# A change to a kernel

A Trainium2 kernel in raw Bass. Each change is traced through the code before it is run; then its result is given, and at the end why.

## The inputs

From the reference program:

~~~python
D_MODEL = 1024
BATCH = 1
SEQ = 512
DEPTH = 2
HEAD_DIM = 64
N_A_LAYERS = DEPTH // 2
N_B_LAYERS = DEPTH - N_A_LAYERS
MAIN_W = (3 * D_MODEL) // 4
DIFF_HEADS = MAIN_W // (2 * HEAD_DIM)
DIFF_W = DIFF_HEADS * 2 * HEAD_DIM
SB_HEADS = MAIN_W // HEAD_DIM
SB_W = SB_HEADS * HEAD_DIM
MEM_HEADS = 4
MEM_LEN = 256
MEM_W = D_MODEL - MAIN_W
MEM_HEAD_DIM = MEM_W // MEM_HEADS
MIX_W = DIFF_W + MEM_W
A_IN = 3 * DIFF_W + MEM_W + MIX_W
B_IN = SB_W + MEM_W + MIX_W
ROPE_DIM = HEAD_DIM // 4
ROPE_THETA = 500000.0
BLOCK = 128
EPS = 1e-6
CHUNK = 64
GM_WIDTH = 1024
GM_GROUPS = 4
GM_BLOCK = 128
MLA_HEADS = 8
MLA_NOPE = 128
MLA_ROPE = 64
MLA_VDIM = 128
MLA_QK_DIM = MLA_NOPE + MLA_ROPE
MLA_Q_RANK = 384
MLA_KV_RANK = 256
MLA_WIDTH = MLA_HEADS * MLA_VDIM
ROPE_THETA_2 = 10000.0
Q_BLOCK = 128
LRU_WIDTH = 1280
LRU_BLOCKS = 16
LRU_BW = LRU_WIDTH // LRU_BLOCKS
LRU_C = 8.0
CONV_W = 4
N_IN = sum(IN_SIZES)
_drawn_inputs = setup_inputs
def setup_inputs(seed=0):
    out = dict(first_inputs(seed))
    for name, value in second_inputs(seed + 1).items():
        if name != "x":
            out[name + "_2"] = value
    return out
def setup_inputs(seed=0):
    import zlib
    import numpy as np
    out = dict(_drawn_inputs(seed))
    spreads = {}
    factors = {'a_q_norm': 4.754,
     'a_k_norm': 4.111,
     'a_lambda_q1': 3.3,
     'a_lambda_k2': 8.0,
     'a_subln': 3.773,
     'kv_norm': 5.679,
     'b_norm': 5.498,
     'mem_norm': 8.0,
     'mem_q_norm': 8.0,
     'mem_k_norm': 8.0,
     'gm_ln_g_2': 40.288,
     'gm_ln_b_2': 42.424,
     'gm_bs_2': 36.8,
     'mla_q_norm_g_2': 23.371,
     'mla_kv_norm_g_2': 22.996,
     'lru_b_a_2': 64.0,
     'lru_b_x_2': 64.0,
     'post_norm_g_2': 23.032,
     'lru_conv_w_2': 4.9,
     'lru_conv_b_2': 8.0,
     'lru_w_a_2': 8.0,
     'lru_w_x_2': 8.0,
     'lru_lambda_2': 8.0,
     'w_proj_c_2': 4.444}
    for name, (base, spread) in spreads.items():
        noise = np.random.default_rng([zlib.crc32(name.encode()), seed]).standard_normal(out[name].shape)
        drawn = base * np.exp(spread * noise) if base else spread * noise
        out[name] = __import__('jax').numpy.asarray(drawn.astype(out[name].dtype))
    for name, factor in factors.items():
        out[name] = (out[name] * factor).astype(out[name].dtype)
    return out
~~~

## The kernel

This version passes the check below. Parts that the changes do not touch are left out, as marked.

~~~python
import math
import numpy as np
import concourse.bass as bass
from concourse import mybir
FP32 = mybir.dt.float32
INT32 = mybir.dt.int32
ACT = mybir.ActivationFunctionType
ALU = mybir.AluOpType
AX_X = mybir.AxisListType.X
P = 128
SEQ, DM = 512, 1024
KT = DM // P
TB = SEQ // P
HD = 64
MAIN = 768
MT = MAIN // P
# ... lines 17 to 21 left out
LH = 8
# ... lines 23 to 29 left out
RING = 6
# ... lines 31 to 80 left out
class Signals:
# ... lines 82 to 85 left out
    def sem(self, kind):
        if kind not in self.sems:
            self.sems[kind] = self.nc.alloc_semaphore(f"{self.section}_{kind}")
            self.counts[kind] = 0
        return self.sems[kind]
    def mark(self, kind, *keys):
        sem = self.sem(kind)
        self.counts[kind] += 1
        for key in keys:
            self.plan[key, self.section] = (kind, self.counts[kind])
        self.plan["total", self.section, kind] = self.counts[kind]
        return sem, 1
    def after(self, *key):
        if not self.rehearsed:
            return self.sem("rehearsal"), 1
        kind, count = self.rehearsed[key, self.section]
        return self.sem(kind), count
# ... lines 103 to 105 left out
def build(nc, stream, x_in, mem_in, pos_in, const_in, lru_in, first_in, layer_in, rows_in, ws_in, out, plans):
# ... lines 107 to 117 left out
    raw = sb("raw", [P, 2, SEQ])
    nrm = sb("nrm", [P, 2, SEQ])
    std = sb("std", [P, 2, SEQ])
    tmp = sb("tmp", [P, SEQ])
    gate = sb("gate", [P, 2, SEQ])
    small = sb("small", [P, 64])
    lam8 = sb("lam8", [P, 2, LT])
    arena = sb("arena", [P, 22528])
    def view(at, *shape):
        n = int(np.prod(shape))
        v = arena[:, at:at + n]
        if len(shape) == 2:
            v = v.rearrange("p (a n) -> p a n", a=shape[0])
        if len(shape) == 3:
            v = v.rearrange("p (a b n) -> p a b n", a=shape[0], b=shape[1])
        return v
    q1, k1, v1 = view(0, MT, SEQ), view(3072, MT, SEQ), view(6144, TB, MAIN)
# ... lines 135 to 141 stand in the diff
    bs = view(6656, 4 * P)
# ... lines 143 to 155 stand in the diff
        return fcol[:, FIRST_COLS[name] + i:FIRST_COLS[name] + i + 1]
    def lc(name, i=0):
        return lcol[:, LAYER_COLS[name] + i:LAYER_COLS[name] + i + 1]
    arrived = [nc.alloc_semaphore(f"slot_arrived{r}") for r in range(RING)]
# ... lines 160 to 166 left out
    first = Signals(nc, "first", plans["first"])
    layer = Signals(nc, "layer", plans["layer"])
    N_CONSTS = 5
    def leave(eng, S, n):
        for sem, total in S.totals():
            eng.wait_ge(sem, total)
        eng.sem_inc(section_left, 1)
# ... lines 174 to 179 stand in the diff
        return 2 if kind == "diff" else 1
    class Counts:
        def __init__(self):
            self.n = dict.fromkeys(("job", "sq", "norm", "turn", "head", "step", "map", "unit", "tile", "gate"), 0)
        def next(self, what):
            self.n[what] += 1
            return self.n[what] - 1
    def sp_program(sp):
# ... lines 188 to 190 left out
        sp.dma_start(tmp[:, :].bitcast(INT32), pos_in[0:1, :].partition_broadcast(P)).then_inc(consts_loaded, 16)
# ... lines 192 to 195 left out
        with sp.Fori(1, turns + 1) as g:
            for r in range(RING):
                src = stream[g * RING + r, :, :]
                sp.wait_ge(slots_used, g * RING + (r + 1 - RING))
                sp.dma_start(ring[:, r, :], src).then_inc(arrived[r], 16)
# ... lines 201 to 206 left out
    def pe_program(pe):
        released = [0]
        class Stream:
# ... lines 210 to 214 left out
            def need(self, name):
                p = self.at[name]
                if name not in self.seen:
                    self.seen.add(name)
                    count = 16 * (p // RING + 1)
                    pe.wait_ge(arrived[p % RING], count if self.l is None else self.l * (16 * NL // RING) + count)
            def finish(self, name):
                self.finish_at(self.at[name] + 1)
# ... lines 223 to 226 left out
        def mm(o, lhsT, rhs, start, stop):
            return nc.tensor.matmul(o, lhsT, rhs, start=start, stop=stop)
        def job(S, C, W, pairs, rows_=P, cols=SEQ):
            j = C.next("job")
            if j >= 2:
                pe.wait_ge(*S.after("read", j - 2))
            for n, (name, lhsT, rhs, key) in enumerate(pairs):
# ... lines 234 to 236 left out
                ins = mm(proj[j % 2][0:rows_, 0:cols], lhsT, rhs, n == 0, n == len(pairs) - 1)
                if n == 0 and released[0]:
                    ins.then_inc(slots_used, released[0])
                    released[0] = 0
            ins.then_inc(*S.mark("projected", ("job", j)))
            return j
        def full(S, C, W, name, src, key, cols=SEQ, release=True):
            s = W.slot(name)
            j = job(S, C, W, [(name, s[:, k * P:k * P + P], src[:, k, 0:cols], key(k) if key else None)
                           for k in range(KT)], cols=cols)
            if release:
                W.finish(name)
            return j
# ... lines 250 to 260 left out
        def squares(S, C, weights, n, cols=SEQ, between=None):
# ... lines 262 to 266 left out
            for i in range(n):
# ... lines 268 to 271 left out
                ins = mm(stat[:, 0:cols], weights, sq[:, t % 2, 0:cols], i == 0, i == n - 1)
                ins.then_inc(*S.mark("summed", ("sq_used", t), ("sums", m)))
        def turn(S, C, swap, n):
            m = C.next("turn")
            pe.wait_ge(*S.after("nrm", n))
            if m:
                pe.wait_ge(*S.after("turned_used", m - 1))
            mm(turned[:, :], swap, nrm[:, n % 2, :], True, True).then_inc(*S.mark("turned", ("turned", m)))
        def heads(S, C, W, jobs, rotate, cols=SEQ):
            n0 = C.n["head"]
            for i in range(len(jobs) + 2):
                if i < len(jobs):
                    jobs[i]()
                    C.next("head")
                if 1 <= i <= len(jobs):
                    squares(S, C, c("heads"), 1, cols)
                if i >= 2 and rotate:
# ... lines 289 to 336 stand in the diff
        pe.wait_ge(*S.after("lam_rows"))
        nc.tensor.matmul(ptp[:, 0:2], c("ones")[0:HD, :], small[0:HD, 8:10], start=True, stop=True)\
            .then_inc(*S.mark("lam_summed", ("lam_summed",)))
        squares(S, C, c("ones"), KT, MEM)
        for l in range(2):
            heads(S, C, W, [lambda i=i, l=l: full(S, C, W, f"mem{l}.k{i}", h, lambda k: ("h", f"mem{l}", k), MEM)
                            for i in range(2)], False, MEM)
            tokens(S, C, W, names(f"mem{l}.v", 2), h, lambda k: ("h", f"mem{l}", k), MEM, 2)
        for l, s in enumerate("ab"):
            squares(S, C, c("ones"), KT)
            src = h
            if s == "a":
# ... lines 349 to 351 left out
                tokens(S, C, W, names("a.v", 4), h, vkey, 512, TB)
                tokens(S, C, W, ["a.v4", "a.v5"], h, vkey, 256, TB)
            else:
                for n in names("b.k", MT):
                    full(S, C, W, n, h2, lambda k: ("h", "kv", k))
                tokens(S, C, W, names("b.v", 4), h2, lambda k: ("h", "kv", k), 512, TB)
                tokens(S, C, W, ["b.v4", "b.v5"], h2, lambda k: ("h", "kv", k), 256, TB)
                for n in names("b.q", MT):
                    full(S, C, W, n, h, lambda k: ("h", "b", k))
# ... lines 361 to 368 stand in the diff
                g = m * DH + t
                a, lo = g // 2, HD * (g % 2)
                return [(q1[lo:lo + HD, a, i * P:i * P + P], k1[lo:lo + HD, a, 0:n])], c("causal")
            def stick_ops(t, e, i, m, n):
                lo = HD * e
                return [(q1[lo:lo + HD, t, i * P:i * P + P], k1[lo:lo + HD, t, 0:n])], c("strict")
            def mem_ops(t, e, i, m, n, l=l):
                lo = HD * e
                return [(qm[lo:lo + HD, t, i * P:i * P + P], km[lo:lo + HD, l, t, :])], None
            if s == "a":
                attention(S, C, "diff", diff_ops, lambda t, e, kb: v1[:, kb, t * P:t * P + P], tile_end)
# ... lines 380 to 390 left out
        with pe.Fori(0, LAYERS) as l:
            S, C = layer, Counts()
            W = Stream(LAYER, NF, l)
# ... lines 394 to 418 left out
            for t in range(LH // 2 + 1):
# ... lines 420 to 422 left out
                if t:
                    turn(S, C, c("swap_b"), n0 + t - 1)
            for t in range(LH):
                up(12 + QR * t, QR, 0)
            for t in range(LH):
                up(36 + KVR * t, KVR, QR)
            W.finish("up6")
            pe.wait_ge(*S.after("heads_ready"))
            pe.wait_ge(*S.after("values_ready"))
            pe.wait_ge(*S.after("tails_ready"))
            def mla_ops(t, e, i, m, n):
# ... lines 434 to 441 stand in the diff
                    pairs = []
                    for k in range(blocks):
                        n = blocks * d + k
                        w = W.slot(f"{s}.proj{n // 8}")
                        pairs.append((f"{s}.proj{n // 8}", w[:, n % 8 * P:n % 8 * P + P], y[:, k, :], ("y", s, k)))
                    job(S, C, W, pairs)
                    after = [f"{s}.proj{blocks * (d + 1) // 8}", f"{s}.merge{d + 1}"] if d < KT - 1 else []
                    W.finish_at(min([W.at[n] for n in after] or [W.at[f"{s}.proj{blocks - 1}"] + 1]))
            out_and_merge("b", KT)
            for g in range(2):
                tokens(S, C, W, names("gv", 8)[4 * g:4 * g + 4], h, hkey, 512, TB)
# ... lines 453 to 469 stand in the diff
            for t in range(LT):
                mine = [n for n, (_, o) in enumerate(GATE_BLOCKS) if o == t]
                for g in range(2):
                    at = 2 * mine[0] + g * len(mine)
                    pairs = []
                    for k, n in enumerate(mine):
                        w = W.slot(f"lg{(at + k) // 8}")
                        pairs.append((f"lg{(at + k) // 8}", w[:, (at + k) % 8 * P:(at + k) % 8 * P + P], xc[:, GATE_BLOCKS[n][0], :],
# ... lines 478 to 490 left out
            for sem, _ in S.totals():
# ... lines 492 to 495 left out
    def act_program(act):
        def do(S, ins, kind, *keys_):
            ins.then_inc(*S.mark(kind, *keys_))
        def squares(S, C, srcs, scale, cols=SEQ):
            for src, key in srcs:
# ... lines 501 to 505 left out
                nc.scalar.activation(sq[:, t % 2, 0:cols], src, ACT.Square).then_inc(*S.mark("squared", ("sq", t)))
            root(S, C, scale, cols)
        def root(S, C, scale, cols=SEQ):
# ... lines 509 to 512 left out
            nc.scalar.activation(std[:, m % 2, 0:cols], stat[:, 0:cols], ACT.Sqrt, bias=small[:, 0:1], scale=scale)\
                .then_inc(*S.mark("rooted", ("std", m)))
        def heads(S, C, n, cols=SEQ):
            for i in range(n + 1):
                if i < n:
# ... lines 518 to 521 left out
                    nc.scalar.activation(raw[:, k % 2, 0:cols], proj[j % 2][:, 0:cols], ACT.Copy)\
                        .then_inc(*S.mark("raw_copied", ("raw", k)))
                    if t >= 2:
                        act.wait_ge(*S.after("sq_used", t - 2))
                    nc.scalar.activation(sq[:, t % 2, 0:cols], proj[j % 2][:, 0:cols], ACT.Square)\
                        .then_inc(*S.mark("squared", ("sq", t), ("read", j)))
                if i:
                    root(S, C, 1.0 / HD, cols)
        def take(S, C, dst, func=ACT.Copy, cols=SEQ, keys_=(), waits=(), **more):
            j = C.next("job")
            act.wait_ge(*S.after("job", j))
            for key in waits:
                act.wait_ge(*S.after(*key))
            nc.scalar.activation(dst, proj[j % 2][:, 0:cols], func, **more)\
                .then_inc(*S.mark("taken", ("read", j), *keys_))
        def take_gate(S, C, func):
            g = C.next("gate")
            take(S, C, gate[:, g % 2, :], func, keys_=[("gate", g)],
# ... lines 540 to 591 stand in the diff
        act.wait_ge(*S.after("angles"))
        nc.scalar.activation(rot[:, 0, :], rot[:, 0, :], ACT.Sin).then_inc(*S.mark("sines", ("cos",)))
        nc.scalar.activation(rot[:, 1, :], rot[:, 1, :], ACT.Sin).then_inc(*S.mark("sines", ("sin",)))
        act.wait_ge(*S.after("lam_summed"))
        nc.scalar.activation(small[:, 10:12], ptp[:, 0:2], ACT.Exp).then_inc(*S.mark("lam_exps", ("lam_exps",)))
        squares(S, C, [(memraw[:, k, :], None) for k in range(KT)], 1.0 / DM, MEM)
        for l in range(2):
            heads(S, C, 2, MEM)
            for b in range(2):
                take(S, C, vm[:, l, b, :], cols=MEM, keys_=[("vm", l, b)])
        for l, s in enumerate("ab"):
# ... lines 603 to 609 left out
            else:
# ... lines 611 to 614 left out
                for b in range(TB):
                    take(S, C, v1[:, b, 512:768], cols=256, keys_=[("values_ready", s)])
                for t in range(MT):
                    take(S, C, q1[:, t, :], keys_=[("bq", t)])
            heads(S, C, 2)
            def tile_end(t, tile, s=s):
                if s == "a" and t < MT:
                    k = C.next("sq")
                    act.wait_ge(*S.after("mix", tile))
                    if k >= 2:
# ... lines 625 to 633 stand in the diff
        leave(act, S, 1)
        act.wait_ge(section_open, 1)
        with act.Fori(0, LAYERS) as l:
            S, C = layer, Counts()
            act.dma_start(lcol[:, :], layer_in[l, :, :]).then_inc(cols_loaded, 16)
            act.dma_start(rot[:, :, :], lru_in).then_inc(cols_loaded, 16)
            squares(S, C, [(x[:, k, :], None) for k in range(KT)], 1.0 / DM)
            for n in range(QR + KVR):
                j, t = C.next("job"), C.next("sq")
                act.wait_ge(*S.after("job", j))
                nc.scalar.activation(craw[:, n, :], proj[j % 2][:, :], ACT.Copy)\
                    .then_inc(*S.mark("raw_copied", ("craw", n)))
                if t >= 2:
                    act.wait_ge(*S.after("sq_used", t - 2))
                nc.scalar.activation(sq[:, t % 2, :], proj[j % 2][:, :], ACT.Square)\
                    .then_inc(*S.mark("squared", ("sq", t), ("read", j)))
                if n in (QR - 1, QR + KVR - 1):
                    root(S, C, 1.0 / (P * (QR if n == QR - 1 else KVR)))
            def take_head():
                k = C.next("head")
                take(S, C, nrm[:, k % 2, :], keys_=[("nrm", k)], waits=[("nrm_used", k - 2)] if k >= 2 else [])
            take_head()
            for g in range(2):
                for b in range(TB):
                    take(S, C, v2[:, b, g * 512:g * 512 + 512], keys_=[("values_ready",)])
            for t in range(LH // 2):
                take_head()
            for t in range(LH):
# ... lines 662 to 668 stand in the diff
                    C.next("job")
            act.wait_ge(*S.after("unit", LH - 1))
            act.dma_start(rows, rows_in[l, :, :, :]).then_inc(rows_loaded, 16)
            act.dma_start(ws, ws_in[l, :, 0:4, :]).then_inc(rows_loaded, 16)
            act.dma_start(bs, ws_in[l, :, 4:8, :].rearrange("p a n -> p (a n)")).then_inc(rows_loaded, 16)
            out_and_merge()
            for g in range(2):
                for b in range(TB):
                    take(S, C, v2[:, b, g * 512:g * 512 + 512], keys_=[("gv_raw", b, g)])
            for b in range(TB):
                act.wait_ge(*S.after("gv_var", b))
                nc.scalar.activation(small[:, 34 + 4 * b:35 + 4 * b], small[:, 33 + 4 * b:34 + 4 * b], ACT.Sqrt,
                                     bias=small[:, 0:1]).then_inc(*S.mark("gv_root", ("gv_std", b)))
            for d in range(KT):
                take(S, C, raw[:, d % 2, :], keys_=[("u", d)], waits=[("u_used", d - 2)] if d >= 2 else [])
# ... lines 684 to 686 left out
            for t in range(LT):
                take(S, C, xpad[:, t % 2, 3:3 + SEQ], keys_=[("xraw", t)],
                     waits=[("xraw_used", t - 2)] if t >= 2 else [])
            act.wait_ge(cols_loaded, 32)
            lam = lcol[:, LAYER_COLS["lam"]:LAYER_COLS["lam"] + LT]
            nc.scalar.activation(lam8[:, 0, :], lam, ACT.Abs).then_inc(*S.mark("rates", ("rate0",)))
            act.wait_ge(*S.after("rate0"))
            nc.scalar.activation(lam8[:, 0, :], lam8[:, 0, :], ACT.Exp, scale=-1.0).then_inc(*S.mark("rates", ("rate1",)))
            act.wait_ge(*S.after("rate1"))
            nc.scalar.activation(lam8[:, 0, :], lam8[:, 0, :], ACT.Ln, bias=1.0).then_inc(*S.mark("rates", ("rate2",)))
            act.wait_ge(*S.after("rates"))
            for t in range(LT):
# ... lines 699 to 701 left out
                take(S, C, r, ACT.Sigmoid, keys_=[("r", t)], waits=w, bias=lc("b_a", t))
                take(S, C, ig, ACT.Sigmoid, keys_=[("ig", t)], bias=lc("b_x", t))
                act.wait_ge(*S.after("r", t))
                nc.scalar.activation(m, r, ACT.Exp, scale=lam8[:, 1, t:t + 1]).then_inc(*S.mark("decay", ("a2", t)))
                nc.scalar.activation(a, r, ACT.Exp, scale=lam8[:, 0, t:t + 1]).then_inc(*S.mark("decay", ("a", t)))
                act.wait_ge(*S.after("rest", t))
                nc.scalar.activation(m, m, ACT.Sqrt).then_inc(*S.mark("decay", ("mult", t)))
# ... lines 709 to 711 left out
            for d in range(KT):
                j, t = C.next("job"), C.next("sq")
                act.wait_ge(*S.after("job", j))
                nc.scalar.activation(h[:, d, :], proj[j % 2][:, :], ACT.Copy)\
                    .then_inc(*S.mark("raw_copied", ("wo", d)))
                if t >= 2 and d >= 2:
                    act.wait_ge(*S.after("sq_used", t - 2))
                nc.scalar.activation(sq[:, t % 2, :], proj[j % 2][:, :], ACT.Square)\
                    .then_inc(*S.mark("squared", ("sq", t), ("read", j)))
# ... lines 721 to 723 left out
    def dve_program(dve):
        chain = [0]
        def link(S, ins, *keys_):
            chain[0] += 1
            ins.then_inc(*S.mark("vector", ("v", chain[0]), *keys_))
            dve.wait_ge(*S.after("v", chain[0]))
        step = link
        def inverse(S, C, cols=SEQ):
# ... lines 732 to 738 left out
        def norm_in(S, C, dst, src, gain, tag, inv=None, cols=SEQ, war=True):
# ... lines 740 to 750 left out
        def rotate(S, C, n, dst, *keys_):
            m = C.next("turn")
            t = nrm[:, n % 2, :]
            dve.wait_ge(*S.after("turned", m))
            link(S, nc.vector.tensor_tensor(tmp[:, :], turned[:, :], rot[:, 1, :], ALU.mult), ("turned_used", m))
            link(S, nc.vector.tensor_tensor(t, t, rot[:, 0, :], ALU.mult))
            step(S, nc.vector.tensor_tensor(dst, t, tmp[:, :], ALU.add), ("nrm_used", n), *keys_)
        def heads(S, C, dsts, gains, rotated, ready, cols=SEQ):
            n0 = C.n["head"]
            for i in range(len(dsts) + 1):
                if i < len(dsts):
# ... lines 762 to 764 left out
                    dve.wait_ge(*S.after("raw", n))
                    dst = nrm[:, n % 2, 0:cols] if rotated else dsts[i]
                    step(S, scaled(dst, raw[:, n % 2, 0:cols], gains[i], s),
                         ("raw_used", n), ("std_used", m), ("nrm", n), *([] if rotated else ready))
                if i and rotated:
# ... lines 770 to 812 stand in the diff
                    if m:
                        link(S, nc.vector.tensor_tensor(r, r, small[:, 12:13], ALU.mult))
                        step(S, nc.vector.scalar_tensor_tensor(out=prob(s, 0)[:, 0:n], in0=prob(s, 1)[:, 0:n],
                                                               scalar=r, in1=prob(s, 0)[:, 0:n], op0=ALU.mult,
                                                               op1=ALU.add), ("prob", s))
                    elif maps(kind) == 2:
                        link(S, nc.vector.tensor_scalar(prob(s, 0)[:, 0:n], prob(s, 0)[:, 0:n], r, None, ALU.mult))
# ... lines 820 to 841 stand in the diff
        c1 = 6.28125
        c2 = 0.0019350051879882812
        c3 = 2 * math.pi - c1 - c2
        magic = 12582912.0
        ang = nrm[:, 0, :]
        link(S, nc.vector.tensor_copy(raw[:, 0, :], tmp[:, :].bitcast(INT32)))
        link(S, nc.vector.tensor_scalar(ang, raw[:, 0, :], c("freq", 1), None, ALU.mult))
# ... lines 849 to 875 left out
        for l, s in enumerate("ab"):
            if s == "a":
                norm_in(S, C, h, x, lambda k: fc("a_norm", k), ("a",))
                heads(S, C, [q1[:, t, :] for t in range(MT)] + [k1[:, t, :] for t in range(MT)],
                      [fc("a_q")] * MT + [fc("a_k")] * MT, True, [("qk_ready", s)])
                C.n["job"] += 2 * TB
            else:
                inv = norm_in(S, C, h2, x, lambda k: fc("kv_norm", k), ("kv",), war=False)
# ... lines 884 to 897 stand in the diff
                attention(S, C, "stick", lambda t, tile: gated(S, C, y[:, t, :], tile, ("y", "b", t)))
            attention(S, C, "mem", lambda t, tile: gated(S, C, y[:, MT + t, :], tile, ("y", s, MT + t)))
            for k in range(KT):
                j = C.next("job")
                dve.wait_ge(*S.after("job", j))
                step(S, nc.vector.tensor_tensor(x[:, k, :], x[:, k, :], proj[j % 2][:, :], ALU.add),
                     ("read", j), ("x", s, k))
        leave(dve, S, 2)
        dve.wait_ge(section_open, 1)
        with dve.Fori(0, LAYERS) as l:
# ... lines 908 to 911 left out
            for n in range(QR + KVR):
                C.next("job")
                if n in (QR - 1, QR + KVR - 1):
                    m, sd = inverse(S, C)
                    for k in (range(QR) if n == QR - 1 else range(QR, QR + KVR)):
                        dve.wait_ge(*S.after("craw", k))
                        gain = lc("cq", k) if k < QR else lc("ckv", k - QR)
                        step(S, scaled(craw[:, k, :], craw[:, k, :], gain, sd), ("c", k), ("std_used", m))
# ... lines 920 to 922 left out
            rotate(S, C, n, kr, ("tails_ready",))
            C.n["job"] += 2 * TB
            for t in range(LH // 2):
# ... lines 926 to 932 stand in the diff
                    C.next("job")
                    g, j = C.next("gate"), C.next("job")
                    dve.wait_ge(*S.after("gate", g))
                    dve.wait_ge(*S.after("job", j))
                    if s == "b":
                        step(S, nc.vector.tensor_tensor(merged[:, d, :], proj[j % 2][:, :], gate[:, g % 2, :], ALU.mult),
                             ("read", j), ("gate_used", g), ("merged", d))
                    else:
                        link(S, nc.vector.tensor_tensor(tmp[:, :], proj[j % 2][:, :], gate[:, g % 2, :], ALU.mult),
# ... lines 942 to 948 left out
            for b in range(TB):
                bn = small[:, 50:62].rearrange("p (a n) -> p a n", a=2)
                for g in range(2):
                    dve.wait_ge(*S.after("gv_raw", b, g))
                    link(S, nc.vector.bn_stats(bn[:, g, :], v2[:, b, g * 512:g * 512 + 512]))
                link(S, nc.vector.bn_aggr(small[:, 32 + 4 * b:34 + 4 * b], small[:, 50:62]), ("gv_var", b))
            for b in range(TB):
                dve.wait_ge(*S.after("gv_std", b))
                sd = small[:, 34 + 4 * b:35 + 4 * b]
                link(S, nc.vector.reciprocal(sd, sd))
                v = v2[:, b, :]
                link(S, nc.vector.tensor_scalar(v, v, small[:, 32 + 4 * b:33 + 4 * b], sd, ALU.subtract, ALU.mult))
                link(S, nc.vector.tensor_tensor(v, v, rows[:, 0, :], ALU.mult))
# ... lines 962 to 972 stand in the diff
            out_and_merge("a")
            link(S, nc.vector.memset(xpad[:, :, 0:3], 0.0), ("xpad_zero",))
            for t in range(LT):
                C.next("job")
                dve.wait_ge(*S.after("xraw", t))
                src, dst = xpad[:, t % 2, :], xc[:, t, :]
                link(S, nc.vector.tensor_scalar(dst, src[:, 0:SEQ], lc("conv", t), lc("conv_b", t), ALU.mult, ALU.add))
                for k in range(1, 4):
                    link(S, nc.vector.scalar_tensor_tensor(out=dst, in0=src[:, k:k + SEQ], scalar=lc("conv", LT * k + t),
# ... lines 982 to 990 left out
            for t in range(LT):
# ... lines 992 to 997 left out
                dve.wait_ge(*S.after("mult", t))
                link(S, nc.vector.tensor_tensor(ig, ig, m, ALU.mult))
                link(S, nc.vector.tensor_tensor_scan(y[:, t, :], a, ig, 0.0, ALU.mult, ALU.add), ("state", t))
            for t in range(LT):
                C.next("job")
                g = C.next("gate")
                dve.wait_ge(*S.after("gate", g))
# ... lines 1005 to 1015 left out
    with nc.Block() as block:
        @block.sync
        def _(sp):
            sp_program(sp)
        @block.tensor
        def _(pe):
            pe_program(pe)
        @block.scalar
        def _(act):
            act_program(act)
        @block.vector
        def _(dve):
# ... lines 1028 to 1067 left out
def lay_out(a):
# ... lines 1069 to 1091 left out
    for l in range(LAYERS):
        f = {}
        u, v, za, cq, ckv, kr, zb, xc, zc, ga, gb, gc = np.split(a["w_in_2"][l], np.cumsum(sizes)[:-1], axis=1)
# ... lines 1095 to 1105 left out
        put(f, "zb", full_tiles(zb))
# ... lines 1107 to 1157 left out
    for _ in range(2):
# ... lines 1159 to 1163 left out
~~~

## The check

Each version is built for the chip and then run in the instruction-level simulator with its race detector on. The run must end, and the outputs must be finite and agree with the reference within bounds. A version can fail by a data race, a semaphore race, a deadlock, NaN or inf, wrong values, a read of memory that it has not written, or a refusal by the build. The simulator fills memory that was never written with NaN and refuses most reads of bytes that still belong to an earlier tile.

## Change 1, to the kernel above

~~~diff
--- before.py
+++ after.py
@@ -135,7 +135,7 @@
     km, vm = view(9216, 2, 2, MEM), view(10240, 2, 2, MEM)
     qm = view(11264, 2, SEQ)
     h2, memraw = view(12288, KT, SEQ), view(12288, KT, MEM)
-    prob1 = view(16384, 4, SEQ)
+    prob1 = h
     pt = view(18432, 2, TB * SEQ)
     merged, qn = view(0, KT, SEQ), view(0, LH, SEQ)
     kn, rows, ws, lru = view(4096, LH, SEQ), view(4096, 2, DM), view(6144, 4, P), view(4096, 8, SEQ)
@@ -143,13 +143,15 @@
     v2, qr, xc = view(8192, TB, DM), view(12288, 4, SEQ), view(8192, LT, SEQ)
     kr = view(14336, SEQ)
     craw, xpad = view(14848, QR + KVR, SEQ), view(14848, 2, 1024)
-    prob2 = view(17408, 2, SEQ)
+    prob2 = view(14848, 4, SEQ)
     def bank(name):
         return nc.alloc_psum_tensor(name, [P, SEQ], FP32)
     proj = [bank("proj0"), bank("proj1")]
     stat, turned = bank("stat"), bank("turned")
     score = [bank("score0"), bank("score1")]
     ptp, mix = bank("ptp"), bank("mix")
+    scores4 = score + proj
+    ptps = [ptp, turned]
     def c(name, n=P):
         return const[:, CONST_COLS[name]:CONST_COLS[name] + n]
     def fc(name, i=0):
@@ -174,6 +176,27 @@
     def tiles_of(kind):
         return {"diff": [[u] for u in range(DH)], "stick": [[2 * t, 2 * t + 1] for t in range(MT)],
                 "mem": [[2 * t, 2 * t + 1] for t in range(2)], "mla": [[u] for u in range(LH)]}[kind]
+    def steps_of(kind):
+        return [(t, e, i) for t, hs in enumerate(tiles_of(kind)) for e in range(len(hs)) for i in range(TB)]
+    def lead(kind):
+        return 1 if kind == "diff" else 3
+    def run(kind, ahead, now, after_tile):
+        steps = steps_of(kind)
+        done = None
+        for z in range(-max(d for _, d in ahead), len(steps)):
+            for f, d in ahead:
+                if 0 <= z + d < len(steps):
+                    f(z + d, *steps[z + d])
+            if z < 0:
+                continue
+            t, e, i = steps[z]
+            now(z, t, e, i)
+            if done is not None:
+                after_tile(*done)
+                done = None
+            if i == TB - 1 and e == len(tiles_of(kind)[t]) - 1:
+                done = (t,)
+        after_tile(*done)
     def keys(kind, i):
         return MEM if kind == "mem" else P * (i + 1)
     def maps(kind):
@@ -289,48 +312,58 @@
                     turn(S, C, c("swap_a"), n0 + i - 2)
         def attention(S, C, kind, score_ops, value, after_tile):
             width = P if kind in ("diff", "mla") else HD
-            steps = [(t, e, i) for t, hs in enumerate(tiles_of(kind)) for e in range(len(hs)) for i in range(TB)]
-            def scores(t, e, i):
+            b0, s0, tile0 = C.n["map"], C.n["step"], C.n["tile"]
+            for j in (1, 2):
+                pe.wait_ge(*S.after("read", C.n["job"] - j))
+            if C.n["turn"]:
+                pe.wait_ge(*S.after("turned_used", C.n["turn"] - 1))
+            def scores(z, t, e, i):
                 for m in range(maps(kind)):
                     b = C.next("map")
-                    if b >= 2:
-                        pe.wait_ge(*S.after("score_used", b - 2))
+                    if b >= 4:
+                        pe.wait_ge(*S.after("score_used", b - 4))
                     n = keys(kind, i)
-                    o = score[b % 2]
+                    o = scores4[b % 4]
                     ops, mask = score_ops(t, e, i, m, n)
-                    for z, (lhsT, rhs) in enumerate(ops):
-                        ins = mm(o[:, 0:n], lhsT, rhs, z == 0, z == len(ops) - 1 and mask is None)
+                    for y_, (lhsT, rhs) in enumerate(ops):
+                        ins = mm(o[:, 0:n], lhsT, rhs, y_ == 0, y_ == len(ops) - 1 and mask is None)
                     if mask is not None:
                         ins = mm(o[:, n - P:n], c("ident"), mask, False, True)
                     ins.then_inc(*S.mark("scored", ("score", b)))
-            scores(*steps[0])
-            for z, (t, e, i) in enumerate(steps):
-                if z + 1 < len(steps):
-                    scores(*steps[z + 1])
+            def now(z, t, e, i):
                 s = C.next("step")
                 pe.wait_ge(*S.after("prob", s))
-                if s:
-                    pe.wait_ge(*S.after("pt", s - 1))
-                src = (prob1[:, 2 * (s % 2), :] if S is first else prob2[:, s % 2, :])
+                if s >= 2:
+                    pe.wait_ge(*S.after("pt", s - 2))
+                src = prob1[:, 2 * (s % 4), :] if S is first else prob2[:, s % 4, :]
                 for kb in range(keys(kind, i) // P):
-                    ins = nc.tensor.transpose(ptp[:, kb * P:kb * P + P], src[:, kb * P:kb * P + P], c("ident"))
+                    ins = nc.tensor.transpose(ptps[s % 2][:, kb * P:kb * P + P], src[:, kb * P:kb * P + P],
+                                              c("ident"))
                 ins.then_inc(*S.mark("transposed", ("ptp", s)))
                 if i == TB - 1:
-                    u = C.next("unit")
-                    tile = C.n["tile"]
-                    pe.wait_ge(*S.after("pt", s))
-                    if e == 0 and tile:
-                        pe.wait_ge(*S.after("mix_used", tile - 1))
-                    nk = keys(kind, TB - 1) // P
-                    o = mix[HD * e:HD * e + width, :]
-                    for kb in range(nk):
-                        q0 = 0 if kind == "mem" else kb * P
-                        ins = mm(o[:, q0:SEQ], value(t, e, kb), pt[:, u % 2, kb * SEQ + q0:kb * SEQ + SEQ],
-                                 kb == 0, kb == nk - 1)
-                    ins.then_inc(*S.mark("mixed", ("unit", u), ("mix", tile)))
-                    if e == len(tiles_of(kind)[t]) - 1:
-                        C.next("tile")
-                        after_tile(t)
+                    late.append((t, e, s))
+                elif late and i == 0:
+                    mixing(*late.pop())
+            late = []
+            def mixing(t, e, s):
+                u = C.next("unit")
+                tile = tile0 + t
+                pe.wait_ge(*S.after("pt", s))
+                if e == 0 and tile:
+                    pe.wait_ge(*S.after("mix_used", tile - 1))
+                nk = keys(kind, TB - 1) // P
+                o = mix[HD * e:HD * e + width, :]
+                for kb in range(nk):
+                    q0 = 0 if kind == "mem" else kb * P
+                    ins = mm(o[:, q0:SEQ], value(t, e, kb), pt[:, u % 2, kb * SEQ + q0:kb * SEQ + SEQ],
+                             kb == 0, kb == nk - 1)
+                ins.then_inc(*S.mark("mixed", ("unit", u), ("mix", tile)))
+            def tile_done(t):
+                if late:
+                    mixing(*late.pop())
+                C.next("tile")
+                after_tile(t)
+            run(kind, [(scores, lead(kind))], now, tile_done)
         S, C = first, Counts()
         W = Stream(FIRST, 0, None)
         pe.wait_ge(consts_loaded, 16 * N_CONSTS)
@@ -361,8 +394,9 @@
             heads(S, C, W, [lambda n=n: full(S, C, W, n, h, lambda k: ("h", s, k)) for n in names(s + ".qm", 2)], False)
             pe.wait_ge(*S.after("heads_ready", s))
             pe.wait_ge(*S.after("values_ready", s))
+            for t in range(KT):
+                full(S, C, W, f"{s}.gate{t}", h, None)
             def tile_end(t, s=s):
-                full(S, C, W, f"{s}.gate{t}", h, None)
                 if s == "a" and t < MT:
                     squares(S, C, c("ones"), 1)
             def diff_ops(t, e, i, m, n):
@@ -434,8 +468,9 @@
                 lo = HD * (t % 2)
                 return [(qn[:, t, i * P:i * P + P], kn[:, t, 0:n]),
                         (qr[lo:lo + HD, t // 2, i * P:i * P + P], kr[lo:lo + HD, 0:n])], c("chunk")
-            attention(S, C, "mla", mla_ops, lambda t, e, kb: v2[:, kb, t * P:t * P + P],
-                      lambda t: full(S, C, W, f"zb{t}", h, None))
+            for t in range(LH):
+                full(S, C, W, f"zb{t}", h, None)
+            attention(S, C, "mla", mla_ops, lambda t, e, kb: v2[:, kb, t * P:t * P + P], lambda t: None)
             def out_and_merge(s, blocks):
                 for d in range(KT):
                     full(S, C, W, f"{s}.merge{d}", h, None, release=False)
@@ -453,17 +488,17 @@
             for d in range(KT):
                 full(S, C, W, f"u{d}", h, None)
                 full(S, C, W, f"za{d}", h, None)
-                b = C.next("map")
-                pe.wait_ge(*S.after("score_used", b - 2))
+                if d >= 2:
+                    pe.wait_ge(*S.after("mixed_used", d - 2))
                 if d == 0:
                     pe.wait_ge(*S.after("ws"))
                 for n in range(TB):
                     if d == 0:
                         pe.wait_ge(*S.after("gv", n))
-                    o = score[b % 2][:, n * P:n * P + P]
+                    o = score[d % 2][:, n * P:n * P + P]
                     mm(o, v2[:, n, d * P:d * P + P], ws[:, d // 2, :], True, False)
                     ins = mm(o, c("ones")[0:1, :], bs[0:1, d // 2 * P:d // 2 * P + P], False, True)
-                ins.then_inc(*S.mark("scored", ("score", b)))
+                ins.then_inc(*S.mark("scored", ("mixed_tokens", d)))
             out_and_merge("a", KT)
             for t in range(LT):
                 full(S, C, W, f"xc{t}", h, None)
@@ -540,52 +575,52 @@
                  waits=[("gate_used", g - 2)] if g >= 2 else [])
         def attention(S, C, kind, after_tile):
             scale = (P + HD) ** -0.5 if kind == "mla" else HD ** -0.5
-            steps = [(t, e, i) for t, hs in enumerate(tiles_of(kind)) for e in range(len(hs)) for i in range(TB)]
-            s_next = [C.n["step"]]
+            s0, b0 = C.n["step"], C.n["map"]
             def prob(s, m):
-                return prob1[:, 2 * (s % 2) + m, :] if S is first else prob2[:, s % 2, :]
-            def probs(t, e, i):
-                s = s_next[0]
-                s_next[0] += 1
-                n = keys(kind, i)
+                return prob1[:, 2 * (s % 4) + m, :] if S is first else prob2[:, s % 4, :]
+            def free(s):
+                if s >= 4:
+                    act.wait_ge(*S.after("ptp", s - 4))
+            def logs(z, t, e, i):
+                s, b = s0 + z, b0 + z
+                w = prob(s, 0)[:, 0:keys(kind, i)]
+                free(s)
+                act.wait_ge(*S.after("score", b))
+                nc.scalar.activation(w, scores4[b % 4][:, 0:keys(kind, i)], ACT.Abs, scale=scale)\
+                    .then_inc(*S.mark("stick_abs", ("abs", b)))
+                act.wait_ge(*S.after("abs", b))
+                nc.scalar.activation(w, w, ACT.Exp, scale=-1.0).then_inc(*S.mark("stick_abs", ("eabs", b)))
+                act.wait_ge(*S.after("eabs", b))
+                nc.scalar.activation(w, w, ACT.Ln, bias=1.0).then_inc(*S.mark("stick_ln", ("ln", b)))
+            def last_exp(z, t, e, i):
+                s, b = s0 + z, b0 + z
+                act.wait_ge(*S.after("stick_log", b))
+                nc.scalar.activation(prob(s, 0)[:, 0:keys(kind, i)], prob(s, 1)[:, 0:keys(kind, i)], ACT.Exp)\
+                    .then_inc(*S.mark("exps", ("prob", s), ("exp", b)))
+            def exps(z, t, e, i):
+                s, n = s0 + z, keys(kind, i)
+                free(s)
                 for m in range(maps(kind)):
-                    b = C.next("map")
-                    if s >= 2:
-                        act.wait_ge(*S.after("ptp", s - 2))
-                    if kind == "stick":
-                        act.wait_ge(*S.after("score", b))
-                        w = prob(s, 0)[:, 0:n]
-                        nc.scalar.activation(w, score[b % 2][:, 0:n], ACT.Abs, scale=scale)\
-                            .then_inc(*S.mark("stick_abs", ("abs", b)))
-                        act.wait_ge(*S.after("abs", b))
-                        nc.scalar.activation(w, w, ACT.Exp, scale=-1.0).then_inc(*S.mark("stick_abs", ("eabs", b)))
-                        act.wait_ge(*S.after("eabs", b))
-                        nc.scalar.activation(w, w, ACT.Ln, bias=1.0).then_inc(*S.mark("stick_ln", ("ln", b)))
-                        act.wait_ge(*S.after("stick_log", b))
-                        nc.scalar.activation(w, prob(s, 1)[:, 0:n], ACT.Exp)\
-                            .then_inc(*S.mark("exps", ("prob", s), ("exp", b)))
-                    else:
-                        act.wait_ge(*S.after("max", b))
-                        nc.scalar.activation(prob(s, m)[:, 0:n], score[b % 2][:, 0:n], ACT.Exp,
-                                             bias=small[:, 16 + b % 4:17 + b % 4], scale=scale,
-                                             accum_out=small[:, 20 + b % 4:21 + b % 4])\
-                            .then_inc(*S.mark("exps", ("exp", b), ("score_used", b)))
-            probs(*steps[0])
-            for z, (t, e, i) in enumerate(steps):
-                if z + 1 < len(steps):
-                    probs(*steps[z + 1])
+                    b = b0 + z * maps(kind) + m
+                    act.wait_ge(*S.after("max", b))
+                    nc.scalar.activation(prob(s, m)[:, 0:n], scores4[b % 4][:, 0:n], ACT.Exp,
+                                         bias=small[:, 16 + b % 4:17 + b % 4], scale=scale,
+                                         accum_out=small[:, 20 + b % 4:21 + b % 4])\
+                        .then_inc(*S.mark("exps", ("exp", b), ("score_used", b)))
+            def now(z, t, e, i):
                 s, u = C.next("step"), C.n["unit"]
                 act.wait_ge(*S.after("ptp", s))
                 if i == 0 and u >= 2:
                     act.wait_ge(*S.after("unit", u - 2))
                 nk = keys(kind, i) // P
                 dst = pt[:, u % 2, :].rearrange("p (k q) -> p k q", k=TB)[:, 0:nk, i * P:i * P + P]
-                nc.scalar.activation(dst, ptp[:, 0:nk * P].rearrange("p (k q) -> p k q", k=nk), ACT.Copy)\
+                nc.scalar.activation(dst, ptps[s % 2][:, 0:nk * P].rearrange("p (k q) -> p k q", k=nk), ACT.Copy)\
                     .then_inc(*S.mark("pt_copied", ("pt", s)))
                 if i == TB - 1:
                     C.next("unit")
-                    if e == len(tiles_of(kind)[t]) - 1:
-                        after_tile(t, C.next("tile"))
+            ahead = [(last_exp, 1), (logs, 3)] if kind == "stick" else [(exps, 1 if kind == "diff" else 2)]
+            run(kind, ahead, now, lambda t: after_tile(t, C.next("tile")))
+            C.n["map"] += maps(kind) * len(steps_of(kind))
         S, C = first, Counts()
         act.wait_ge(consts_loaded, 16 * N_CONSTS)
         act.wait_ge(*S.after("eps"))
@@ -625,9 +660,9 @@
                         act.wait_ge(*S.after("sq_used", k - 2))
                     nc.scalar.activation(sq[:, k % 2, :], mix[:, :], ACT.Square)\
                         .then_inc(*S.mark("squared", ("sq", k)))
-                take_gate(S, C, ACT.Silu)
-                if s == "a" and t < MT:
                     root(S, C, 1.0 / P)
+            for t in range(KT):
+                take(S, C, y[:, t, :], ACT.Silu, keys_=[("silu", s, t)], waits=[("x", "a", KT - 1)] if s == "b" else [])
             attention(S, C, "diff" if s == "a" else "stick", tile_end)
             attention(S, C, "mem", lambda t, tile: tile_end(MT + t, tile))
             C.n["job"] += KT
@@ -662,7 +697,9 @@
                 take(S, C, qn[:, t, :])
             for t in range(LH):
                 take(S, C, kn[:, t, :], keys_=[("heads_ready",)])
-            attention(S, C, "mla", lambda t, tile: take_gate(S, C, ACT.Silu))
+            for t in range(LH):
+                take(S, C, y[:, t, :], ACT.Silu, keys_=[("silu", "b", t)])
+            attention(S, C, "mla", lambda t, tile: None)
             def out_and_merge():
                 for d in range(KT):
                     take_gate(S, C, ACT.Sigmoid)
@@ -770,43 +807,34 @@
                     rotate(S, C, n0 + i - 1, dsts[i - 1], *ready)
         def attention(S, C, kind, finish):
             scale = (P + HD) ** -0.5 if kind == "mla" else HD ** -0.5
-            steps = [(t, e, i) for t, hs in enumerate(tiles_of(kind)) for e in range(len(hs)) for i in range(TB)]
-            s_next = [C.n["step"]]
+            s0, b0 = C.n["step"], C.n["map"]
             def prob(s, m):
-                return prob1[:, 2 * (s % 2) + m, :] if S is first else prob2[:, s % 2, :]
-            def heads_of(t, e, i):
-                s = s_next[0]
-                s_next[0] += 1
-                n = keys(kind, i)
+                return prob1[:, 2 * (s % 4) + m, :] if S is first else prob2[:, s % 4, :]
+            def sticks(z_, t, e, i):
+                s, b, n = s0 + z_, b0 + z_, keys(kind, i)
+                z = scores4[b % 4][:, 0:n]
+                w, run_ = prob(s, 1)[:, 0:n], prob(s, 0)[:, 0:n]
+                if s >= 4:
+                    dve.wait_ge(*S.after("prob", s - 4))
+                dve.wait_ge(*S.after("ln", b))
+                link(S, nc.vector.tensor_scalar(w, z, scale, 0.0, ALU.mult, ALU.max))
+                link(S, nc.vector.tensor_tensor_scan(w[:, ::-1], w[:, ::-1], run_[:, ::-1], 0.0, ALU.add, ALU.add))
+                step(S, nc.vector.scalar_tensor_tensor(out=w, in0=z, scalar=scale, in1=w, op0=ALU.mult,
+                                                       op1=ALU.subtract), ("stick_log", b), ("score_used", b))
+            def maxima(z_, t, e, i):
                 for m in range(maps(kind)):
-                    b = C.next("map")
+                    b = b0 + maps(kind) * z_ + m
+                    if b >= 4:
+                        dve.wait_ge(*S.after("exp", b - 4))
                     dve.wait_ge(*S.after("score", b))
-                    z = score[b % 2][:, 0:n]
-                    if kind == "stick":
-                        w, run = prob(s, 1)[:, 0:n], prob(s, 0)[:, 0:n]
-                        if s >= 2:
-                            dve.wait_ge(*S.after("prob", s - 2))
-                        dve.wait_ge(*S.after("ln", b))
-                        link(S, nc.vector.tensor_scalar(w, z, scale, 0.0, ALU.mult, ALU.max))
-                        link(S, nc.vector.tensor_tensor_scan(w[:, ::-1], w[:, ::-1], run[:, ::-1], 0.0,
-                                                             ALU.add, ALU.add))
-                        step(S, nc.vector.scalar_tensor_tensor(out=w, in0=z, scalar=scale, in1=w, op0=ALU.mult,
-                                                               op1=ALU.subtract), ("stick_log", b), ("score_used", b))
-                    else:
-                        if b >= 4:
-                            dve.wait_ge(*S.after("exp", b - 4))
-                        top = small[:, 24 + b % 4:25 + b % 4]
-                        link(S, nc.vector.reduce_max(top, z, AX_X))
-                        step(S, nc.vector.tensor_scalar(small[:, 16 + b % 4:17 + b % 4], top, -scale, None, ALU.mult),
-                             ("max", b))
-            def weights(t, e, i):
-                s = C.next("step")
-                n = keys(kind, i)
-                if kind == "stick":
-                    return
-                b0 = C.n["map"] - maps(kind) * (2 if s_next[0] - s == 2 else 1)
+                    top = small[:, 24 + b % 4:25 + b % 4]
+                    link(S, nc.vector.reduce_max(top, scores4[b % 4][:, 0:keys(kind, i)], AX_X))
+                    step(S, nc.vector.tensor_scalar(small[:, 16 + b % 4:17 + b % 4], top, -scale, None, ALU.mult),
+                         ("max", b))
+            def weights(z_, t, e, i):
+                s, n = s0 + z_, keys(kind, i)
                 for m in range(maps(kind)):
-                    b = b0 + m
+                    b = b0 + maps(kind) * z_ + m
                     dve.wait_ge(*S.after("exp", b))
                     r = small[:, 28 + b % 4:29 + b % 4]
                     link(S, nc.vector.reciprocal(r, small[:, 20 + b % 4:21 + b % 4]))
@@ -820,22 +848,19 @@
                     else:
                         step(S, nc.vector.tensor_scalar(prob(s, 0)[:, 0:n], prob(s, 0)[:, 0:n], r, None, ALU.mult),
                              ("prob", s))
-            heads_of(*steps[0])
-            for z, (t, e, i) in enumerate(steps):
-                if z + 1 < len(steps):
-                    heads_of(*steps[z + 1])
-                weights(t, e, i)
-                if i == TB - 1:
-                    C.next("unit")
-                    if e == len(tiles_of(kind)[t]) - 1:
-                        finish(t, C.next("tile"))
+            if kind == "stick":
+                ahead = [(sticks, 2)]
+            elif kind == "diff":
+                ahead = [(weights, 0), (maxima, 1)]
+            else:
+                ahead = [(weights, 1), (maxima, 3)]
+            run(kind, ahead, lambda z, t, e, i: (C.next("step"), C.next("unit") if i == TB - 1 else None),
+                lambda t: finish(t, C.next("tile")))
+            C.n["map"] += maps(kind) * len(steps_of(kind))
         def gated(S, C, dst, tile, *keys_):
-            C.next("job")
-            g = C.next("gate")
             dve.wait_ge(*S.after("mix", tile))
-            dve.wait_ge(*S.after("gate", g))
-            step(S, nc.vector.tensor_tensor(dst, mix[:, :], gate[:, g % 2, :], ALU.mult),
-                 ("mix_used", tile), ("gate_used", g), *keys_)
+            dve.wait_ge(*S.after("silu", *keys_[0][1:]))
+            step(S, nc.vector.tensor_tensor(dst, mix[:, :], dst, ALU.mult), ("mix_used", tile), *keys_)
         S, C = first, Counts()
         step(S, nc.vector.memset(small[:, 0:1], EPS), ("eps",))
         dve.wait_ge(consts_loaded, 16 * N_CONSTS)
@@ -884,14 +909,12 @@
                 norm_in(S, C, h, x, lambda k: fc("b_norm", k), ("b",), inv)
                 C.n["job"] += 2 * MT + 2 * TB
             heads(S, C, [qm[:, t, :] for t in range(2)], [fc("mem_q", l)] * 2, False, [("heads_ready", s)])
+            C.n["job"] += KT
             def diff_finish(t, tile):
-                C.next("job")
-                g = C.next("gate")
                 m, sd = inverse(S, C)
-                dve.wait_ge(*S.after("gate", g))
                 link(S, scaled(tmp[:, :], mix[:, :], small[:, 13:14], sd), ("mix_used", tile), ("std_used", m))
-                step(S, nc.vector.tensor_tensor(y[:, t, :], tmp[:, :], gate[:, g % 2, :], ALU.mult),
-                     ("gate_used", g), ("y", "a", t))
+                dve.wait_ge(*S.after("silu", "a", t))
+                step(S, nc.vector.tensor_tensor(y[:, t, :], tmp[:, :], y[:, t, :], ALU.mult), ("y", "a", t))
             if s == "a":
                 attention(S, C, "diff", diff_finish)
             else:
@@ -926,7 +949,7 @@
                 C.next("job")
                 n = C.next("head")
                 rotate(S, C, n, qr[:, t, :], ("tails_ready",))
-            C.n["job"] += 2 * LH
+            C.n["job"] += 3 * LH
             attention(S, C, "mla", lambda t, tile: gated(S, C, y[:, t, :], tile, ("y", "b", t)))
             def out_and_merge(s):
                 for d in range(KT):
@@ -962,11 +985,11 @@
                 step(S, nc.vector.tensor_tensor(v, v, rows[:, 1, :], ALU.add), ("gv", b))
             for d in range(KT):
                 C.n["job"] += 2
-                g, b = C.next("gate"), C.next("map")
-                dve.wait_ge(*S.after("score", b))
+                g = C.next("gate")
+                dve.wait_ge(*S.after("mixed_tokens", d))
                 dve.wait_ge(*S.after("u", d))
-                link(S, nc.vector.tensor_tensor(tmp[:, :], score[b % 2][:, :], raw[:, d % 2, :], ALU.mult),
-                     ("score_used", b), ("u_used", d))
+                link(S, nc.vector.tensor_tensor(tmp[:, :], score[d % 2][:, :], raw[:, d % 2, :], ALU.mult),
+                     ("mixed_used", d), ("u_used", d))
                 dve.wait_ge(*S.after("gate", g))
                 step(S, nc.vector.tensor_tensor(y[:, d, :], tmp[:, :], gate[:, g % 2, :], ALU.mult),
                      ("gate_used", g), ("y", "a", d))
~~~

### Trace

1. The hunks, in order:
 - `prob1 = h`, eight slots of 512. `prob2 = view(14848, 4, SEQ)`, inside the old `craw`/`xpad` range. `scores4 = score + proj`, `ptps = [ptp, turned]`.
 - New `steps_of`, `lead`, `run`.
 - PE attention: four score banks, two transpose banks, `mixing` delayed one step.
 - Gates and `zb` hoisted before attention, their results stored in `y`.
 - Token mixing gets its own keys `mixed_tokens`/`mixed_used`.
 - ACT attention is split into `logs`, `last_exp`, `exps`; DVE into `sticks`, `maxima`, `weights`. Job counters are moved.

2. Arena. `prob2` covers 14848 to 16896. `kr` ends at 14848 and `pt` starts at 18432, so both are clear; `craw` is 14848 to 17408. Could ACT write `prob2` while PE still reads `craw`? `exps` waits `("max", b)`, `maxima` waits `("score", b)`, and PE issues scores after all `up` jobs. The Trainium skill states that MATMULs complete in program order, so the increment covers those reads. `xpad` is used only after `out_and_merge("a")`, behind later jobs. Closed.

3. `prob1 = h`. Slots are 2*(s%4)+m, at most 7, and `h` has KT = 8. In the first section `h` is read by v/q/k, `qm` and gate jobs. The gate jobs now stand before `attention`, whose only `h` accesses are prob. The first ACT write into `h` follows `("score", 0)`, hence gate 7. In stick, DVE writes prob(s,1) after `("ln", b)`, which follows a score. For section b, DVE rewrites `h` after `("job", j)` of the last projection, issued after every transpose. The layer never uses `prob1`. Clear.

4. PSUM proj as score banks. `for j in (1, 2): pe.wait_ge(*S.after("read", C.n["job"] - j))`: both last gate jobs are read before a score lands in proj0/1. In the other direction, the first projection job waits, for its proj bank, only `("read", j - 2)`. Is the last score in proj consumed? PE's transpose of each step waits `("prob", s)`, which DVE gives after `("exp", b)`, or ACT after `stick_log`. All reads are behind it. The next attention waits `score_used` b-4; `map` grows alike on three engines: PE by `next`, ACT and DVE by `+= maps*len(steps)`.

5. `turned` as a transpose bank. PE waits `turned_used` of the last turn. Step s writes `ptps[s % 2]` after `("pt", s - 2)`. Step 0 writes `ptp`, earlier read by the `lam_exps` activation; ACT runs that before `exps`, on which `prob` rests. Closed.

6. Walk of mla, leads PE 3, DVE weights 1/maxima 3, ACT exps 2. z=-3: PE scores 0, DVE maxima 0. z=-2: ACT exps 0. z=-1: DVE weights 0 waits exp 0. z=0: PE scores 3 (b<4, no wait), transposes 0 after prob 0; ACT exps 2 waits max 2, done by DVE at z=-1; ACT copies ptp 0. Middle z=5: PE scores 8 waits `score_used` 4, ACT's exps 4 at z=2; DVE weights 6 waits exp 6, ACT at z=4; maxima 8 waits exp 4 and score 8, which PE issues before transposing 5. ACT exps 7 waits ptp 3, already passed. Last z=31: only transposes, copy and the final `after_tile`. No cycle.

7. Walk of diff, two maps. At z DVE does weights(z), then maxima(z+1); maxima waits exp of step z-1. ACT at z does exps(z+1), waiting max(z+1); weights(z) needs exps(z), done by ACT at z-1. PE scores(z+1) needs `score_used` of step z-1. At tile end, z=3 sets `done`; at z=4 PE transposes 4, mixes unit 0 after `pt` 3, then `squares` waits ACT's square. ACT at z=4 did exps 5 and copy 4 first, and max 5 was issued by DVE before `finish`. Closed.

8. Stick: ACT at z does last_exp(z+1), logs(z+3); DVE does sticks(z+2). last_exp(z+1) needs DVE at z-1; sticks(z+2) needs `ln` from ACT at z-1; logs(z+3) needs score from PE at z, which needs `score_used` z-1. Slot s reuse: ACT waits ptp s-4, DVE waits prob s-4. The scan's read of `run_` precedes `stick_log`, so last_exp's overwrite is ordered. No deadlock.

9. Small columns. Bias 16+b%4 is rewritten after `("exp", b - 4)`. Accumulator 20+b%4 is rewritten by exp b, after max b; on DVE that follows weights of step z+1 while max is z+3 (mla), or z against z+1 (diff), so the reciprocal of b-4 is done, and `step = link` waits each completion. Closed.

10. `mix` and `pt`. `late` holds one entry: appended at i=3, popped at the next i=0 or by `tile_done`. For two-head tiles the `("mix", tile)` key is overwritten by e=1's later count, so consumers await both halves. e=0 of the next tile waits `mix_used`. ACT at unit u, i=0 waits unit u-2, which PE mixed at unit u-1, i=0. No circle.

11. Counters. First: PE qm 2, gates 8, proj 8; ACT heads 2, takes 8, `+= KT`; DVE `+= KT`, then proj. Layer: qn 8, kn 8, zb 8; DVE `3 * LH`. The gate counter now starts at the merges on both ACT and DVE. The weight order in the ring is kept: gates still stand between `qm` and `proj`, `zb` after the `up` weights.

12. `y`. In b, silu waits `("x", "a", KT - 1)`, after all projections that read `y`. `gated` waits `("silu", s, t)` from `keys_[0][1:]`; names match the marks, and the layer uses "b" in both. `gated` takes one PSUM input only, legal for VectorE. The layer's loop-end synchronisation lies in omitted lines, but its shape is unchanged.

13. Token mixing: d<2 needs no wait, because mla's reads of score0/1 precede prob and PE's transposes; d>=2 waits `mixed_used` d-2. `rows`/`ws` still load after `("unit", LH - 1)`, by which all `kn` reads are complete.

14. No fault stands. The riskiest access is PE's scores into proj0/proj1, closed by the two `("read", ...)` waits before and by `("prob", s)` after; next is prob over `h`, closed by hoisting the gates. A pass is expected, with some doubt left for the omitted lines.

Verdict before the run: it passes the check (chance of passing: 86 in 100).

### Result

The version passed the check.

## Why change 1 passed

A near version deadlocked:

~~~text
DeadlockException: Deadlock detected!
simulate(): machine quiescent with 9 timeline(s) still parked — deadlock:
  Core 0: ACT waits for DVE, DVE waits for ACT.
  The program has branches, so an instruction said to be still to come may never run.
  Core 0: ACT is stuck at I-5489 (Activation, kernel.py:598): first_vector (Sem113) is 452 and must be >= 455. DVE I-7979 (TensorScalarPtr, kernel.py:820) would add 1, but DVE is stuck at it; 223 more instructions would add to it.
[cut]
~~~

From that version to this one:

~~~diff
--- before.py
+++ after.py
@@ -183,12 +183,12 @@
     def run(kind, ahead, now, after_tile):
         steps = steps_of(kind)
-        for f, d in ahead:
-            for z in range(min(d, len(steps))):
-                f(z, *steps[z])
         done = None
-        for z, (t, e, i) in enumerate(steps):
+        for z in range(-max(d for _, d in ahead), len(steps)):
             for f, d in ahead:
-                if z + d < len(steps):
+                if 0 <= z + d < len(steps):
                     f(z + d, *steps[z + d])
+            if z < 0:
+                continue
+            t, e, i = steps[z]
             now(z, t, e, i)
             if done is not None:
@@ -855,6 +855,4 @@
             else:
                 ahead = [(weights, 1), (maxima, 3)]
-            if kind != "stick":
-                ahead = ahead[::-1]
             run(kind, ahead, lambda z, t, e, i: (C.next("step"), C.next("unit") if i == TB - 1 else None),
                 lambda t: finish(t, C.next("tile")))
~~~

The riskiest place is the start of the stick schedule on ACT, where `ahead = [(last_exp, 1), (logs, 3)]` lists the consumer first. For one step, `last_exp` waits `("stick_log", b)`, which DVE's `sticks` gives only after `("ln", b)`, which ACT's own `logs` gives. ACT must therefore issue `logs(0)` before `last_exp(0)`.

`for z in range(-max(d for _, d in ahead), len(steps)):` with `if 0 <= z + d < len(steps):` keeps that order: `logs(0)` at z=-3, `logs(1)` at z=-2, then `last_exp(0)` and `logs(2)` at z=-1. DVE's `sticks(0)`, at its z=-2, needs only `ln` 0 from this attention; its wait on `("prob", s - 4)` is for a step of the attention before.

The near version ran each function's whole lead in list order, so `last_exp(0)` preceded every `logs`. Its message fits: ACT waits for `first_vector` to go from 452 to 455, three increments, and `sticks` makes exactly three (`link`, `link`, `step`). DVE stands at a TensorScalarPtr, as the first of the three, `tensor_scalar(w, z, scale, 0.0, ...)`, would while waiting for `ln`. The hunk headers confirm the two: `run` has the same number of lines in both versions, so counting from +575 and +807 puts `last_exp`'s activation at line 598 and that `tensor_scalar` at line 820. The other lines that differ, the reversed `ahead` on DVE, do not apply to stick. The rule comes from the code: an in-order ACT program must not wait on a result that depends on its own later instruction.

The trace in hindsight. The forecast was right. Step 8 decides it: "last_exp(z+1) needs DVE at z-1" and "sticks(z+2) needs `ln` from ACT at z-1" recount correctly, and they hold at negative z because `run` starts there. Step 8 did not walk the stick start by hand, though step 6 walked that of mla; by its offsets `last_exp(0)` follows `logs(0)` by two trips. Step 12 left the layer's loop-end ordering to omitted lines, and part of step 11's weight order rests on an unprinted stream layout. The pass settles both doubts for the simulator only; the chip was not run.

To carry over. When a software pipeline gets several lead distances, run its start-up trips per engine and check that no function waits on a result depending on a later call in that same engine's program, above all where the consumer is listed before its producer.
